# Mixer attention of the first block: new PSUM banks, steps and square-buffer slots for the per-head mean of squares

A Trainium2 kernel in raw Bass, reviewed for correctness before it was run.

## The reference

~~~python
import math
import jax, jax.numpy as jnp
from jax import lax
import numpy as np
D_MODEL = 1024
BATCH = 1
SEQ = 512
DEPTH = 2
POOL_WIDTH = D_MODEL // 4
FOURIER_WIDTH = D_MODEL // 4
ATTN_WIDTH = D_MODEL // 2
POOL_WINDOWS = (2, 4, 8, 16)
N_POOL_GROUPS = len(POOL_WINDOWS)
POOL_GROUP_DIM = POOL_WIDTH // N_POOL_GROUPS
N_FOURIER_GROUPS = 4
FOURIER_GROUP_DIM = FOURIER_WIDTH // N_FOURIER_GROUPS
ATTN_HEADS = 4
ATTN_HEAD_DIM = ATTN_WIDTH // (2 * ATTN_HEADS)
ATTN_V_DIM = 2 * ATTN_HEAD_DIM
Q_BLOCK = 128
D_FF = 2816
IN_COLS = POOL_WIDTH + FOURIER_WIDTH + 3 * ATTN_WIDTH
NORM_EPS = 1e-6
def alibi_slopes(n_heads):
    return jnp.array([2.0 ** (-8.0 * (i + 1) / n_heads) for i in range(n_heads)], dtype=jnp.float32)
def lambda_init_fn(layer_idx):
    return 0.8 - 0.6 * math.exp(-0.3 * layer_idx)
def rmsnorm(x, g):
    xf = x.astype(jnp.float32)
    y = xf * lax.rsqrt(jnp.mean(xf * xf, axis=-1, keepdims=True) + NORM_EPS)
    return (y * g.astype(jnp.float32)).astype(x.dtype)
def swiglu(x, w_gate, w_up, w_down):
    return (jax.nn.silu(x @ w_gate) * (x @ w_up)) @ w_down
def pool_mixer(a, pool_w, pool_scale):
    B, S, _ = a.shape
    af = a.reshape(B, S, N_POOL_GROUPS, POOL_GROUP_DIM).astype(jnp.float32)
    prefix = jnp.concatenate(
        [jnp.zeros((B, 1, N_POOL_GROUPS, POOL_GROUP_DIM), jnp.float32), jnp.cumsum(af, axis=1)], axis=1)
    t = jnp.arange(S)
    outs = []
    for g, w in enumerate(POOL_WINDOWS):
        left = w // 2
        right = w - 1 - left
        hi = jnp.minimum(t + right + 1, S)
        lo = jnp.maximum(t - left, 0)
        pg = prefix[:, :, g]
        win_sum = jnp.take(pg, hi, axis=1) - jnp.take(pg, lo, axis=1)
        cnt = (hi - lo).astype(jnp.float32)[None, :, None]
        outs.append(win_sum / cnt - af[:, :, g])
    m = jnp.stack(outs, axis=2).astype(a.dtype)
    y = jnp.einsum('bsgc,gcd->bsgd', m, pool_w).reshape(B, S, POOL_WIDTH)
    return y * pool_scale
def fourier_mixer(f, fourier_w):
    B, S, _ = f.shape
    f4 = f.reshape(B, S, N_FOURIER_GROUPS, FOURIER_GROUP_DIM).astype(jnp.float32)
    y = jnp.real(jnp.fft.fft2(f4, axes=(1, 3), norm='ortho'))
    y = y.astype(f.dtype).reshape(B, S, FOURIER_WIDTH)
    return y @ fourier_w
def diff_attention(q, k, v, lam, lam_init, head_norm):
    B, S = q.shape[0], q.shape[1]
    n_blk = S // Q_BLOCK
    scale = ATTN_HEAD_DIM ** -0.5
    slopes = alibi_slopes(ATTN_HEADS)
    kpos = jnp.arange(S, dtype=jnp.float32)
    qb = q.reshape(B, n_blk, Q_BLOCK, ATTN_HEADS, 2, ATTN_HEAD_DIM).transpose(1, 0, 2, 3, 4, 5)
    def one_block(args):
        q_blk, i = args
        qpos = (i * Q_BLOCK + jnp.arange(Q_BLOCK)).astype(jnp.float32)
        bias = -slopes[:, None, None] * jnp.abs(qpos[:, None] - kpos[None, :])
        s = jnp.einsum('bqhjd,bkhjd->bhjqk', q_blk, k).astype(jnp.float32) * scale + bias[None, :, None]
        p = jax.nn.softmax(s, axis=-1)
        attn = p[:, :, 0] - lam.astype(jnp.float32) * p[:, :, 1]
        return jnp.einsum('bhqk,bkhe->bqhe', attn.astype(v.dtype), v)
    o = lax.map(one_block, (qb, jnp.arange(n_blk)))
    o = o.transpose(1, 0, 2, 3, 4).reshape(B, S, ATTN_HEADS, ATTN_V_DIM)
    o = rmsnorm(o, head_norm.reshape(ATTN_HEADS, ATTN_V_DIM)) * (1.0 - lam_init)
    return o.reshape(B, S, ATTN_WIDTH)
def first_inputs(seed: int = 0) -> dict:
    key = jax.random.key(seed)
    ks = jax.random.split(key, 24)
    f32 = jnp.float32
    def nrm(k, shape, fan_in):
        return jax.random.normal(k, shape, f32) * (fan_in ** -0.5)
    def gain(k, shape):
        return 1.0 + 0.05 * jax.random.normal(k, shape, f32)
    return {
        "x": jax.random.normal(ks[0], (BATCH, SEQ, D_MODEL), f32),
        "ffn1_norm": gain(ks[1], (DEPTH, D_MODEL)),
        "ffn1_w_gate": nrm(ks[2], (DEPTH, D_MODEL, D_FF), D_MODEL),
        "ffn1_w_up": nrm(ks[3], (DEPTH, D_MODEL, D_FF), D_MODEL),
        "ffn1_w_down": nrm(ks[4], (DEPTH, D_FF, D_MODEL), D_FF),
        "mix_norm": gain(ks[5], (DEPTH, D_MODEL)),
        "w_in": nrm(ks[6], (DEPTH, D_MODEL, IN_COLS), D_MODEL),
        "pool_w": nrm(ks[7], (DEPTH, N_POOL_GROUPS, POOL_GROUP_DIM, POOL_GROUP_DIM), POOL_GROUP_DIM),
        "pool_scale": gain(ks[8], (DEPTH, POOL_WIDTH)),
        "fourier_w": nrm(ks[9], (DEPTH, FOURIER_WIDTH, FOURIER_WIDTH), FOURIER_WIDTH),
        "lam_q1": 0.1 * jax.random.normal(ks[10], (DEPTH, ATTN_HEAD_DIM), f32),
        "lam_k1": 0.1 * jax.random.normal(ks[11], (DEPTH, ATTN_HEAD_DIM), f32),
        "lam_q2": 0.1 * jax.random.normal(ks[12], (DEPTH, ATTN_HEAD_DIM), f32),
        "lam_k2": 0.1 * jax.random.normal(ks[13], (DEPTH, ATTN_HEAD_DIM), f32),
        "attn_head_norm": gain(ks[14], (DEPTH, ATTN_WIDTH)),
        "w_out": nrm(ks[15], (DEPTH, D_MODEL, D_MODEL), D_MODEL),
        "ffn2_norm": gain(ks[16], (DEPTH, D_MODEL)),
        "ffn2_w_gate": nrm(ks[17], (DEPTH, D_MODEL, D_FF), D_MODEL),
        "ffn2_w_up": nrm(ks[18], (DEPTH, D_MODEL, D_FF), D_MODEL),
        "ffn2_w_down": nrm(ks[19], (DEPTH, D_FF, D_MODEL), D_FF),
        "final_norm": gain(ks[20], (D_MODEL,)),
    }
def first_block(x, ffn1_norm, ffn1_w_gate, ffn1_w_up, ffn1_w_down, mix_norm, w_in, pool_w, pool_scale,
              fourier_w, lam_q1, lam_k1, lam_q2, lam_k2, attn_head_norm, w_out,
              ffn2_norm, ffn2_w_gate, ffn2_w_up, ffn2_w_down, final_norm):
    B, S, _ = x.shape
    c0 = POOL_WIDTH
    c1 = c0 + FOURIER_WIDTH
    c2 = c1 + ATTN_WIDTH
    c3 = c2 + ATTN_WIDTH
    for l in range(DEPTH):
        h = rmsnorm(x, ffn1_norm[l])
        x = x + 0.5 * swiglu(h, ffn1_w_gate[l], ffn1_w_up[l], ffn1_w_down[l])
        h = rmsnorm(x, mix_norm[l])
        p = h @ w_in[l]
        a = p[..., :c0]
        f = p[..., c0:c1]
        q = p[..., c1:c2].reshape(B, S, ATTN_HEADS, 2, ATTN_HEAD_DIM)
        k = p[..., c2:c3].reshape(B, S, ATTN_HEADS, 2, ATTN_HEAD_DIM)
        v = p[..., c3:].reshape(B, S, ATTN_HEADS, ATTN_V_DIM)
        lam_init = lambda_init_fn(l)
        lam = (jnp.exp(jnp.sum(lam_q1[l].astype(jnp.float32) * lam_k1[l].astype(jnp.float32)))
               - jnp.exp(jnp.sum(lam_q2[l].astype(jnp.float32) * lam_k2[l].astype(jnp.float32)))
               + lam_init)
        y_pool = pool_mixer(a, pool_w[l], pool_scale[l])
        y_four = fourier_mixer(f, fourier_w[l])
        y_attn = diff_attention(q, k, v, lam, lam_init, attn_head_norm[l]).astype(x.dtype)
        y = jnp.concatenate([y_pool, y_four, y_attn], axis=-1) @ w_out[l]
        x = x + y
        h = rmsnorm(x, ffn2_norm[l])
        x = x + 0.5 * swiglu(h, ffn2_w_gate[l], ffn2_w_up[l], ffn2_w_down[l])
    return rmsnorm(x, final_norm)
HEAD_DIM = 64
N_HEADS_MOBA = 6
N_HEADS_DIL = 6
N_HEADS_MEM = 4
D_MOBA = N_HEADS_MOBA * HEAD_DIM
D_DIL = N_HEADS_DIL * HEAD_DIM
D_MEM = N_HEADS_MEM * HEAD_DIM
D_MIX = D_MOBA + D_DIL + D_MEM
D_IN = 4 * D_MOBA + 4 * D_DIL + 2 * D_MEM
N_MEM = 256
MOBA_BLOCK = 256
MOBA_TOPK = 3
MOBA_Q_CHUNK = 32
DIL_PATTERNS = ((128, 1), (512, 4), (2048, 16))
ROPE_THETA = 10000.0
EPS = 1e-6
def rms_norm(x, g):
    xf = x.astype(jnp.float32)
    y = xf * lax.rsqrt(jnp.mean(xf * xf, axis=-1, keepdims=True) + EPS)
    return (y * g.astype(jnp.float32)).astype(x.dtype)
def rope(x):
    T = x.shape[2]
    half = HEAD_DIM // 2
    inv = ROPE_THETA ** (-jnp.arange(half, dtype=jnp.float32) / half)
    ang = jnp.arange(T, dtype=jnp.float32)[:, None] * inv[None, :]
    cos, sin = jnp.cos(ang), jnp.sin(ang)
    x1 = x[..., :half].astype(jnp.float32)
    x2 = x[..., half:].astype(jnp.float32)
    out = jnp.concatenate([x1 * cos - x2 * sin, x2 * cos + x1 * sin], axis=-1)
    return out.astype(x.dtype)
def to_heads(t, n):
    B, T, _ = t.shape
    return t.reshape(B, T, n, HEAD_DIM).transpose(0, 2, 1, 3)
def from_heads(t):
    B, H, T, dh = t.shape
    return t.transpose(0, 2, 1, 3).reshape(B, T, H * dh)
def moba_attention(q, k, v):
    B, H, T, dh = q.shape
    nb = -(-T // MOBA_BLOCK)
    Tp = nb * MOBA_BLOCK
    pad = ((0, 0), (0, 0), (0, Tp - T), (0, 0))
    q, k, v = jnp.pad(q, pad), jnp.pad(k, pad), jnp.pad(v, pad)
    kb = k.reshape(B, H, nb, MOBA_BLOCK, dh)
    vb = v.reshape(B, H, nb, MOBA_BLOCK, dh)
    k_mean = jnp.mean(kb.astype(jnp.float32), axis=3)
    topk = min(MOBA_TOPK, nb - 1)
    n_chunks = Tp // MOBA_Q_CHUNK
    q_chunks = q.reshape(B, H, n_chunks, MOBA_Q_CHUNK, dh).transpose(2, 0, 1, 3, 4)
    b_ix = jnp.arange(B)[:, None, None, None]
    h_ix = jnp.arange(H)[None, :, None, None]
    scale = dh ** -0.5
    def one_chunk(args):
        ci, qc = args
        start = ci * MOBA_Q_CHUNK
        c = start // MOBA_BLOCK
        q_pos = start + jnp.arange(MOBA_Q_CHUNK)
        k_pos = c * MOBA_BLOCK + jnp.arange(MOBA_BLOCK)
        own_k = lax.dynamic_index_in_dim(kb, c, axis=2, keepdims=False)
        own_v = lax.dynamic_index_in_dim(vb, c, axis=2, keepdims=False)
        s_own = jnp.einsum('bhqd,bhkd->bhqk', qc, own_k).astype(jnp.float32) * scale
        s_own = jnp.where(k_pos[None, :] <= q_pos[:, None], s_own, -jnp.inf)
        if topk == 0:
            p = jax.nn.softmax(s_own, axis=-1).astype(vb.dtype)
            return jnp.einsum('bhqk,bhkd->bhqd', p, own_v)
        gate = jnp.einsum('bhqd,bhnd->bhqn', qc.astype(jnp.float32), k_mean)
        gate = jnp.where(jnp.arange(nb) < c, gate, -jnp.inf)
        _, idx = lax.top_k(gate, topk)
        valid = idx < c
        sel_k = kb[b_ix, h_ix, idx]
        sel_v = vb[b_ix, h_ix, idx]
        s_sel = jnp.einsum('bhqd,bhqnkd->bhqnk', qc, sel_k).astype(jnp.float32) * scale
        s_sel = jnp.where(valid[..., None], s_sel, -jnp.inf)
        s_sel = s_sel.reshape(B, H, MOBA_Q_CHUNK, topk * MOBA_BLOCK)
        p = jax.nn.softmax(jnp.concatenate([s_own, s_sel], axis=-1), axis=-1).astype(vb.dtype)
        p_own = p[..., :MOBA_BLOCK]
        p_sel = p[..., MOBA_BLOCK:].reshape(B, H, MOBA_Q_CHUNK, topk, MOBA_BLOCK)
        return (jnp.einsum('bhqk,bhkd->bhqd', p_own, own_v)
                + jnp.einsum('bhqnk,bhqnkd->bhqd', p_sel, sel_v))
    out = lax.map(one_chunk, (jnp.arange(n_chunks, dtype=jnp.int32), q_chunks))
    return out.transpose(1, 2, 0, 3, 4).reshape(B, H, Tp, dh)[:, :, :T]
def dilated_attention(q, k, v):
    B, H, T, dh = q.shape
    scale = dh ** -0.5
    outs, lses = [], []
    for window, dil in DIL_PATTERNS:
        W = window // dil
        n = -(-T // (W * dil))
        L = n * W * dil
        pad = ((0, 0), (0, 0), (0, L - T), (0, 0))
        def split(t):
            return jnp.pad(t, pad).reshape(B, H, n, W, dil, dh).transpose(0, 1, 4, 2, 3, 5)
        qs, ks, vs = split(q), split(k), split(v)
        prev = ((0, 0), (0, 0), (0, 0), (1, 0), (0, 0), (0, 0))
        k_cat = jnp.concatenate([jnp.pad(ks, prev)[:, :, :, :-1], ks], axis=4)
        v_cat = jnp.concatenate([jnp.pad(vs, prev)[:, :, :, :-1], vs], axis=4)
        s = jnp.einsum('bhrnqd,bhrnkd->bhrnqk', qs, k_cat).astype(jnp.float32) * scale
        i = jnp.arange(W)[:, None]
        j = jnp.arange(2 * W)[None, :]
        band = (j >= i) & (j <= i + W)
        first = (jnp.arange(n)[:, None, None] > 0) | (j[None] >= W)
        s = jnp.where(band[None] & first, s, -jnp.inf)
        lse = jax.nn.logsumexp(s, axis=-1)
        p = jnp.exp(s - lse[..., None]).astype(v.dtype)
        o = jnp.einsum('bhrnqk,bhrnkd->bhrnqd', p, v_cat)
        outs.append(o.transpose(0, 1, 3, 4, 2, 5).reshape(B, H, L, dh)[:, :, :T])
        lses.append(lse.transpose(0, 1, 3, 4, 2).reshape(B, H, L)[:, :, :T])
    w = jax.nn.softmax(jnp.stack(lses, axis=0), axis=0)
    o_all = jnp.stack(outs, axis=0).astype(jnp.float32)
    return jnp.einsum('pbht,pbhtd->bhtd', w, o_all).astype(q.dtype)
def memory_attention(q, k, v):
    s = jnp.einsum('bhqd,bhkd->bhqk', q, k).astype(jnp.float32) * (HEAD_DIM ** -0.5)
    p = jax.nn.softmax(s, axis=-1).astype(v.dtype)
    return jnp.einsum('bhqk,bhkd->bhqd', p, v)
def hybrid_layer(x, mem, norm_g, w_in, w_out, mem_norm_g, w_mem_kv, qk_g):
    h = rms_norm(x, norm_g)
    proj = jnp.einsum('btd,de->bte', h, w_in)
    sizes = [D_MOBA] * 4 + [D_DIL] * 4 + [D_MEM] * 2
    cuts = [int(c) for c in np.cumsum(sizes)[:-1]]
    a_q, a_k, a_v, a_g, b_q, b_k, b_v, b_g, m_q, m_g = jnp.split(proj, cuts, axis=-1)
    qa = rope(rms_norm(to_heads(a_q, N_HEADS_MOBA), qk_g[0]))
    ka = rope(rms_norm(to_heads(a_k, N_HEADS_MOBA), qk_g[1]))
    oa = from_heads(moba_attention(qa, ka, to_heads(a_v, N_HEADS_MOBA)))
    qb = rope(rms_norm(to_heads(b_q, N_HEADS_DIL), qk_g[2]))
    kb = rope(rms_norm(to_heads(b_k, N_HEADS_DIL), qk_g[3]))
    ob = from_heads(dilated_attention(qb, kb, to_heads(b_v, N_HEADS_DIL)))
    mkv = jnp.einsum('bmd,de->bme', rms_norm(mem, mem_norm_g), w_mem_kv)
    m_k, m_v = jnp.split(mkv, 2, axis=-1)
    qm = rms_norm(to_heads(m_q, N_HEADS_MEM), qk_g[4])
    km = rms_norm(to_heads(m_k, N_HEADS_MEM), qk_g[5])
    om = from_heads(memory_attention(qm, km, to_heads(m_v, N_HEADS_MEM)))
    y = jnp.concatenate([oa * jax.nn.silu(a_g), ob * jax.nn.silu(b_g), om * jax.nn.silu(m_g)], axis=-1)
    return x + jnp.einsum('bte,ed->btd', y, w_out)
def second_inputs(seed: int = 0) -> dict:
    key = jax.random.key(seed)
    ks = jax.random.split(key, 10)
    f32 = jnp.float32
    x = jax.random.normal(ks[0], (BATCH, SEQ, D_MODEL), f32)
    mem = jax.random.normal(ks[1], (BATCH, N_MEM, D_MODEL), f32)
    norm_g = 1.0 + 0.02 * jax.random.normal(ks[2], (DEPTH, D_MODEL), f32)
    w_in = jax.random.normal(ks[3], (DEPTH, D_MODEL, D_IN), f32) * D_MODEL ** -0.5
    w_out = jax.random.normal(ks[4], (DEPTH, D_MIX, D_MODEL), f32) * (D_MIX ** -0.5) / math.sqrt(2 * DEPTH)
    mem_norm_g = 1.0 + 0.02 * jax.random.normal(ks[5], (DEPTH, D_MODEL), f32)
    w_mem_kv = jax.random.normal(ks[6], (DEPTH, D_MODEL, 2 * D_MEM), f32) * D_MODEL ** -0.5
    qk_g = 1.0 + 0.02 * jax.random.normal(ks[7], (DEPTH, 6, HEAD_DIM), f32)
    return {"x": x, "mem": mem, "norm_g": norm_g, "w_in": w_in, "w_out": w_out,
            "mem_norm_g": mem_norm_g, "w_mem_kv": w_mem_kv, "qk_g": qk_g}
def second_block(x, mem, norm_g, w_in, w_out, mem_norm_g, w_mem_kv, qk_g):
    for layer in range(DEPTH):
        x = hybrid_layer(x, mem, norm_g[layer], w_in[layer], w_out[layer],
                         mem_norm_g[layer], w_mem_kv[layer], qk_g[layer])
    return x
def setup_inputs(seed=0):
    out = dict(first_inputs(seed))
    for name, value in second_inputs(seed + 1).items():
        if name != "x":
            out[name + "_2"] = value
    return out
def reference(
    x, ffn1_norm, ffn1_w_gate, ffn1_w_up, ffn1_w_down, mix_norm, w_in, pool_w, pool_scale,
    fourier_w, lam_q1, lam_k1, lam_q2, lam_k2, attn_head_norm, w_out, ffn2_norm, ffn2_w_gate,
    ffn2_w_up, ffn2_w_down, final_norm, mem_2, norm_g_2, w_in_2, w_out_2, mem_norm_g_2,
    w_mem_kv_2, qk_g_2,
):
    x = first_block(
        x, ffn1_norm, ffn1_w_gate, ffn1_w_up, ffn1_w_down, mix_norm, w_in, pool_w, pool_scale,
        fourier_w, lam_q1, lam_k1, lam_q2, lam_k2, attn_head_norm, w_out, ffn2_norm,
        ffn2_w_gate, ffn2_w_up, ffn2_w_down, final_norm,
    )
    return second_block(
        x, mem_2, norm_g_2, w_in_2, w_out_2, mem_norm_g_2, w_mem_kv_2, qk_g_2,
    )
_drawn_inputs = setup_inputs
def setup_inputs(seed=0):
    import zlib
    import numpy as np
    out = dict(_drawn_inputs(seed))
    spreads = {}
    factors = {'mem_2': 2.718, 'norm_g_2': 8.0, 'mem_norm_g_2': 8.0, 'qk_g_2': 8.0}
    for name, (base, spread) in spreads.items():
        noise = np.random.default_rng([zlib.crc32(name.encode()), seed]).standard_normal(out[name].shape)
        drawn = base * np.exp(spread * noise) if base else spread * noise
        out[name] = __import__('jax').numpy.asarray(drawn.astype(out[name].dtype))
    for name, factor in factors.items():
        out[name] = (out[name] * factor).astype(out[name].dtype)
    return out
~~~

## The kernel before

This version passed the check below.

Parts that the change does not touch are left out, as marked.

~~~python
from contextlib import ExitStack
import math
import numpy as np
import concourse.bass as bass
from concourse import mybir
F32 = mybir.dt.float32
F32R = mybir.dt.float32r
ALU = mybir.AluOpType
ACT = mybir.ActivationFunctionType
AX_X = mybir.AxisListType.X
P = 128
D = 1024
T = 512
KB = D // P
TB = T // P
LAYERS = 2
FF = 2816
FB = FF // P
PANEL = 2048
LO_PARTS = 4
EPS = 1e-6
MASKED = -1e30
UP_PANELS = FB
DOWN_PANELS = FB // 2
FFN_PANELS = UP_PANELS + DOWN_PANELS
MIX_PANELS = 12
OUT_PANELS = 4
LAYER1_PANELS = 2 * FFN_PANELS + MIX_PANELS + OUT_PANELS
GROUPS = 8
LAYER2_PANELS = 2 * GROUPS + OUT_PANELS
BASE2 = LAYERS * LAYER1_PANELS
ALL_PANELS = BASE2 + LAYERS * LAYER2_PANELS
SPARE_PANELS = 2
DOWN_ORDER = [4, 5, 6, 7, 0, 1, 2, 3]
DONE_ORDER = [0, 1, 4, 6, 7, 5, 2, 3]
WARM = 6
X_PAIRS = [0, 4, 6, 2]
SUM_BANK = 4
HEADS1 = 4
UNITS1 = HEADS1 * TB
SLOPES = [2.0 ** (-8.0 * (i + 1) / HEADS1) for i in range(HEADS1)]
PAD = 8
WINDOWS = (2, 4, 8, 16)
TOE = 2 * T - P
G_FFN1, G_MIX, G_FFN2, G_POOL, G_HEAD, G_KEEP, G_LAM, NV1 = 0, 8, 16, 24, 26, 30, 31, 32
G_NORM, G_MEM, G_QK, NV2 = 0, 8, 16, 32
C_ID, C_MEAN, C_HALF, C_HEAD = range(4)
NC = 4 * P + 1
MIX_ORDER = (
    [("a", c, 0) for c in range(2)]
    + [("f", c, 1 if c else None) for c in range(2)]
    + [("q", c, 2 + c // 2 if c % 2 else None) for c in range(4)]
    + [("fc", t, 4 if t == 3 else None) for t in range(4)]
    + [("k", c, 5 + c // 2 if c % 2 else None) for c in range(4)]
    + [("v", t, 8 if t == 3 else None) for t in range(4)]
    + [("yf", c, 10 if c else None) for c in range(2)]
    + [("pool", c, None) for c in range(2)]
    + [("four", c, 11 if c else None) for c in range(2)]
)
BEFORE1 = 20
MIX_UNITS = [(kind, c, i % 4 if i < BEFORE1 else 2 + c, ends) for i, (kind, c, ends) in enumerate(MIX_ORDER)]
FILL_STEPS = {5: 20, 7: 21, 8: 22, 9: 23, 10: 24, 11: 25}
NORM_STEPS = {UNITS1 + 1: 0, UNITS1 + 2: 1, UNITS1 + 4: 2, UNITS1 + 7: 3}
WHOLE = ("q", "k", "v")
NORMED = ("a", "f")
NU = len(MIX_UNITS)
NORMED_BEFORE = [sum(u[0] in NORMED for u in MIX_UNITS[:i]) for i in range(NU + 1)]
SPLIT_BEFORE = [sum(u[0] not in WHOLE for u in MIX_UNITS[:i]) for i in range(NU + 1)]
READY_BEFORE = [sum(u[3] is None for u in MIX_UNITS[:i]) for i in range(NU + 1)]
READY1 = READY_BEFORE[NU]
STEPS = 8
MEM_UNITS = 2 * TB
GROUP_PAIRS = GROUPS - 2
UNITS2 = MEM_UNITS + GROUP_PAIRS * TB
class Stage:
    def __init__(self, l, gi, branch):
        self.l, self.gi, self.branch = l, gi, branch
        self.memory = branch is None
        self.last = gi == GROUPS - 1
        if self.memory:
            self.every, self.widths = 1, [256] * MEM_UNITS
            self.u0, self.outs0 = UNITS2 * l, GROUPS * l
        else:
            self.every, self.widths = 2, [P * (b + 1) for b in range(TB)]
            self.u0 = UNITS2 * l + MEM_UNITS + TB * (gi - 2)
            self.outs0 = GROUPS * l + gi
LAG_ATT = 1
LAG_TR = 2
LAG_OUT = 3
LAG_Y = 4
Y_ORDER = [6, 7, 0, 1, 2, 3, 4, 5]
def lagged(here, before, s, lag):
    i = s - lag
    stage = here if i >= 0 else before
    i %= STEPS
    if stage is None or s - lag >= STEPS or i % stage.every:
        return None
    return stage, i // stage.every
def ends_group(u):
    return u % TB == TB - 1
def run_stages(l, step, producer, last=None, tail=None):
    before = None
    for gi in range(1, GROUPS):
        here = Stage(l, gi, None if gi == 1 else (gi - 2) // 3)
        produce = producer(l, gi) if gi + 1 < GROUPS else last
        for s in range(STEPS):
            step(here, before, s, produce)
# ... lines 108 to 110 left out
def shape_constants():
# ... lines 112 to 115 left out
    consts[:, C_HALF * P:(C_HALF + 1) * P] = (i[:, None] // 64 == i[None] // 64) / 64.0
    consts[:, C_HEAD * P:(C_HEAD + 1) * P] = 1.0 / P
    consts[:, NC - 1] = EPS
    lag = i[:, None] + (T - P) - np.arange(TOE)[None]
# ... lines 120 to 148 left out
def build(nc, x, mem, stream, vecs, consts, dist, masks, recip, rope, out):
    ctx = ExitStack()
    with ctx:
        def sb(name, shape, dt=F32, stack=ctx):
            return stack.enter_context(nc.sbuf_tensor(name, shape, dt))
        def sem(name):
            return ctx.enter_context(nc.semaphore(name))
# ... lines 156 to 164 left out
        mix = ExitStack()
        q_sb = sb("q_sb", [P, HEADS1, T], F32, mix)
        k_sb = sb("k_sb", [P, HEADS1, T], F32, mix)
        v_sb = sb("v_sb", [P, TB, 512], F32, mix)
        fc_hi = sb("fc_hi", [P, TB, 512], F32R, mix)
# ... lines 170 to 173 left out
        m_lo = sb("m_lo", [P, 2, T], F32R, mix)
        bias = sb("bias", [P, 2, TOE], F32, mix)
        dist_sb = sb("dist_sb", [P, TOE], F32, mix)
        prob1 = sb("prob1", [P, 2, 2, T], F32, mix)
# ... lines 178 to 222 left out
        eps2 = sb("eps2", [P, T])
        sq = sb("sq", [P, 2, T])
        ms = sb("ms", [P, 2, T])
        guess = sb("guess", [P, 2, T])
        newt = sb("newt", [P, 2, T])
# ... lines 228 to 233 left out
        tick = sb("tick", [P, 2])
        eps = cst[:, NC - 1:NC]
        def const(i):
            return cst[:, i * P:(i + 1) * P]
        ps = ctx.enter_context(nc.psum_tensor("ps", [P, 8, 512], F32))
# ... lines 239 to 271 left out
        unit_hi = sem("unit_hi")
        unit_lo = sem("unit_lo")
        pooled = sem("pooled")
        bias_ready = sem("bias_ready")
# ... lines 276 to 358 left out
        def _(pe):
# ... lines 360 to 367 left out
            def first_panel(n, p, s):
# ... lines 369 to 379 left out
                pe.wait_ge(square_sum, n + 1)
                pe.matmul(ps[:, SUM_BANK, :], const(C_MEAN), sq[:, 0, :], start=True, stop=True).then_inc(mean_ready, 1)
            def up(p, c, s):
                panel(p)
# ... lines 384 to 402 left out
            def feed_forward(n, F, p0, odd):
# ... lines 404 to 409 left out
                if n == 0:
                    two_up(1)
                    pe.wait_ge(mem_sq, 2)
                    pe.matmul(ps[:, 5, 0:256], const(C_MEAN), mem_sqs[:, 0, 0:256],
                              start=True, stop=True).then_inc(mem_sum, 1)
                with pe.Fori(2 if n == 0 else 1, FB // 2) as i:
# ... lines 416 to 442 left out
            def mixer1(l, n, p0):
                lo0 = NU * l
                def finish(i, mm):
                    mm.then_inc(unit_ready if MIX_UNITS[i][3] is None else panel_done, 1)
                def free_bank(i):
                    pe.wait_ge(unit_lo, lo0 + i - 3)
                def feature_major(i, j):
                    w = [t[:, (j + 1) % 2, :].rearrange("p (k g n) -> p k g n", k=KB, g=2) for t in (w_hi, w_lo)]
# ... lines 451 to 463 left out
                for tb in range(TB):
                    mm = pe.transpose(ps[:, SUM_BANK, P * tb:P * tb + P], guess[:, 0, P * tb:P * tb + P],
                                      const(C_ID))
                mm.then_inc(rstd_turned, 1)
                for j in (2, 3):
# ... lines 469 to 505 left out
                def fill(s):
# ... lines 507 to 511 left out
                    elif s < 10:
                        c = s - 8
                        if c == 0:
                            part(p0 + 11, 1)
                        pe.wait_ge(unit_lo, lo0 + 21 + c)
                        pe.wait_ge(pooled, 2 * l + c + 1)
                        w = slice(512 + P * c, 512 + P * c + P)
                        mm = three(ps[:, 2 + c, :], w_hi[:, 0, w], w_lo[:, 0, w],
                                   m_hi[:, c, :], m_lo[:, c, :], True, True)
                    elif s < 12:
                        c = s - 10
                        pe.wait_ge(unit_lo, lo0 + 23 + c)
                        for k in range(2):
                            w = slice(256 * k + P * c, 256 * k + P * c + P)
                            mm = three(ps[:, 2 + c, :], w_hi[:, 0, w], w_lo[:, 0, w],
                                       f_hi[:, k, :], f_lo[:, k, :], k == 0, k == 1)
                    elif s >= UNITS1:
                        if s == UNITS1:
                            panel(p0 + MIX_PANELS)
                            pe.wait_ge(s_max, 2 * (u0 + UNITS1))
                            pe.wait_ge(unit_lo, lo0 + NU)
                        for k in range(s - UNITS1, KB - 1 if s == UNITS1 + 5 else s - UNITS1 + 1):
                            if k >= 4:
                                pe.wait_ge(s_y, HEADS1 * l + k - 3)
                            for g in range(2):
                                project(0, g, 1, k, k)
                        if s == UNITS1 + 5:
                            panel(p0 + MIX_PANELS + 1)
                            for g in range(2):
                                if g:
                                    pe.wait_ge(s_oms, HEADS1 * (l + 1))
                                for k in range(KB - 1):
                                    project(1, g, 0, k, k)
                    if s in FILL_STEPS:
                        finish(FILL_STEPS[s], mm)
                pe.wait_ge(unit_lo, lo0 + BEFORE1)
                u0 = UNITS1 * l
                for s in range(UNITS1 + 6):
                    if s < UNITS1:
                        h, b = units1[s]
                        for j in range(2):
                            if s >= 1:
                                pe.wait_ge(s_max, 2 * (u0 + s) + j - 1)
                            r, c = slice(64 * j, 64 * j + 64), slice(P * b, P * b + P)
                            mm = pe.matmul(ps[:, j, :], q_sb[r, h, c], k_sb[r, h, :], start=True, stop=True)
                            mm.then_inc(s_scores, 1)
                    if 3 <= s <= UNITS1 + 2:
                        u = s - 3
                        pe.wait_ge(s_att, u0 + u + 1)
                        if u >= 2:
                            pe.wait_ge(s_thi, u0 + u - 1)
                        for kb in range(TB):
                            mm = pe.transpose(ps[:, 4 + u % 2, P * kb:P * kb + P],
                                              att1[:, u % 2, P * kb:P * kb + P], const(C_ID))
                        mm.then_inc(s_tr, 1)
                    if s >= 5 and (s - 5) % 2 == 1 and s - 5 < UNITS1:
                        h, b = units1[s - 5]
                        pe.wait_ge(s_thi, u0 + s - 4)
                        if h and b == 1:
                            pe.wait_ge(s_oms, HEADS1 * l + h)
                        q = slice(P * (b - 1), P * (b + 1))
                        for kb in range(TB):
                            c = slice(P * h, P * h + P)
                            mm = pe.matmul(ps[:, 6 + h % 2, q], v_sb[:, kb, c], at_sb[:, kb, q],
                                           start=kb == 0, stop=kb == TB - 1)
                        mm.then_inc(s_o, 1)
                    if s >= 6 and (s - 6) % TB == TB - 1 and s - 6 < UNITS1:
                        h = (s - 6) // TB
                        pe.wait_ge(s_osq, HEADS1 * l + h + 1)
                        if h:
                            pe.wait_ge(s_oraw, (HEADS1 - 1) * l + h)
                        pe.matmul(ps[:, 7 - h % 2, :], const(C_HEAD), sq[:, 0, :],
                                  start=True, stop=True).then_inc(s_osum, 1)
                    fill(s)
                project_out(p0 + MIX_PANELS, 1, lambda k: pe.wait_ge(s_y, HEADS1 * l + k - 3),
                            begun=(KB - 1, KB - 1, 0, 0), frees=True)
            def chunk_slices(s):
                return [t[:, s, :].rearrange("p (k g n) -> p k g n", k=KB, g=2) for t in (w_hi, w_lo)]
            def mem_chunk(c, p, act_hi, act_lo, width):
                w = chunk_slices(c // 2)
                for k in range(KB):
                    if c % 2 == 0 and k % 2 == 0:
                        part(p + c // 2, k // 2)
                    mm = three(ps[:, c, 0:width], w[0][:, k, c % 2, :], w[1][:, k, c % 2, :],
                               act_hi[:, k, :], act_lo[:, k, :], k == 0, k == KB - 1)
                mm.then_inc(panel_done if c % 2 else chunk_ready, 1)
            def head_mean(G, j, width):
                pe.wait_ge(hn_in, 2 * G + j + 1)
                pe.matmul(ps[:, 5 + 2 * j, 0:width], const(C_HALF), sq[:, j, 0:width],
                          start=True, stop=True).then_inc(hn_mm, 1)
            def scores(stage, u):
                b, w = u % TB, slice(0, stage.widths[u])
                c = slice(P * b, P * b + P)
                for h in range(2):
                    r = slice(64 * h, 64 * h + 64)
                    if stage.memory:
                        q, k = mq[r, u // TB, c], km[r, u // TB, w]
                    else:
                        q, k = qk[r, 0, c], qk[r, 1, w]
                    mm = pe.matmul(ps[:, h, w], q, k, start=True, stop=True)
                return mm
            def outputs(stage, u):
                kbs = 2 if stage.memory else TB
                for kb in range(kbs):
                    for h in range(2):
                        r = slice(64 * h, 64 * h + 64)
                        if stage.memory:
                            c, v = slice(0, T), vm[:, kb, u // TB, h, r]
                        else:
                            c, v = slice(P * kb, T), vp[:, kb, h, r]
                        mm = pe.matmul(ps[r, 5, c], v, pt[:, h, kb, c], start=kb == 0, stop=kb == kbs - 1)
                return mm
            def attention_step(here, before, s, produce):
                unit = lagged(here, before, s, 0)
                if unit:
                    stage, u = unit
                    if s == 0 and not here.memory:
# ... lines 629 to 644 left out
                if unit:
# ... lines 646 to 651 left out
                    for h in range(2):
                        for kb in range(stage.widths[u] // P):
# ... lines 654 to 656 left out
                            else:
                                dst, src = ps[:, 2 + h, P * kb:P * kb + P], att2[:, h, P * kb:P * kb + P]
                            mm = pe.transpose(dst, src, const(C_ID))
                    mm.then_inc(t_tr, 1)
                if produce:
                    produce(s)
                if here and not here.memory and s == 3:
                    pe.wait_ge(v_in, 7 * here.l + here.gi)
                    pe.wait_ge(t_y, GROUPS * here.l + here.gi)
                    for tb in range(TB):
                        mm = pe.transpose(ps[:, 5, P * tb:P * tb + P],
                                          hraw[:, 0, P * tb:P * tb + P], const(C_ID))
                    mm.then_inc(v_tr, 1)
            def pieces(p, c, bank, ks):
# ... lines 671 to 678 left out
            def producer(l, gi):
                base = BASE2 + LAYER2_PANELS * l
                G = GROUPS * l + gi + 1
# ... lines 682 to 686 left out
                def mean(j):
                    pe.matmul(ps[:, 7, :], const(C_HALF), sq[:, j, :], start=True, stop=True).then_inc(hn_mm, 1)
                def step(s):
                    if gi == 1 and s == 0:
# ... lines 691 to 711 left out
            def stack2(l):
# ... lines 713 to 723 left out
                pe.wait_ge(square_sum, n + 1)
                mm = pe.matmul(ps[:, 6, :], const(C_MEAN), y[:, 0, :], start=True, stop=True)
                if l == 0:
                    mm = pe.matmul(ps[:, 4, :], const(C_MEAN), prob2[:, 1, :], start=True, stop=True)
                mm.then_inc(mean_ready, 1)
                mem_chunk(1, p0 + 2, h_hi, h_lo, T)
# ... lines 730 to 735 left out
                for c in range(2):
                    for tb in range(2):
                        mm = pe.transpose(ps[:, 4, 256 * tb + P * c:256 * tb + P * c + P],
                                          hraw[:, c, P * tb:P * tb + P], const(C_ID))
                mm.then_inc(v_tr, 1)
                mem_chunk(3, p0 + 2, h_hi, h_lo, T)
# ... lines 742 to 766 left out
            pe.wait_ge(lam_in, 1)
            pe.matmul(ps[:, 7, 0:4], newt[0:64, 0, 0:P], ms[0:64, 0, 0:4],
                      start=True, stop=True).then_inc(lam_mm, 1)
            pe.wait_ge(in_cst, 16)
# ... lines 771 to 779 left out
        def _(act):
# ... lines 781 to 788 left out
            def guesses(src, width, done):
                w = slice(0, width)
                act.activation(guess[:, 0, w], src, ACT.Abs_reciprocal_sqrt, bias=eps)
                act.activation(ms[:, 0, w], src, ACT.Identity, bias=eps)
                act.drain()
                act.activation(newt[:, 0, w], guess[:, 0, w], ACT.Square).then_inc(done, 1)
            def pair_guesses(width):
                w = slice(0, width)
                act.activation(guess[:, :, w], ms[:, :, w], ACT.Abs_reciprocal_sqrt)
                act.drain()
                act.activation(newt[:, :, w], guess[:, :, w], ACT.Square).then_inc(hn_guess, 1)
            def gain1(l, at):
                return v1_all[:, NV1 * l + at:NV1 * l + at + KB]
            def gained(n, gain, last_panel=None, odd=0, h_used=False, begin=False):
                def square(i):
                    slot = (sq[:, 0, :], sq[:, 1, :], hraw[:, 0, :], hraw[:, 1, :],
                            ps[:, 4, :], ps[:, 6, :], ps[:, 7, :], ps[:, 5, :])[i]
                    act.activation(slot, x_sb[:, DONE_ORDER[i], :], ACT.Square).then_inc(square_ready, 1)
                def high(i):
                    m = DONE_ORDER[i]
# ... lines 809 to 823 left out
                if begin:
                    split(1, 1)
                    act.wait_ge(lam_mm, 1)
                    act.activation(ms[:, 1, 8:12], ps[:, 7, 0:4], ACT.Exp).then_inc(lam_exp, 1)
                    act.drain()
                if last_panel is not None:
# ... lines 830 to 834 left out
            def gained2(n, gain, last_panel, h_used):
                def square(i):
                    act.activation(y[:, i, :], x_sb[:, DONE_ORDER[i], :], ACT.Square).then_inc(square_ready, 1)
                def high(i):
                    m = DONE_ORDER[i]
# ... lines 840 to 852 left out
            def feed_forward(F, p0, odd, before_two=False):
# ... lines 854 to 858 left out
                if F == 0:
                    two_silu(0)
                    act.wait_ge(in_two, 16)
                    act.activation(mem_sqs[:], mem_sb[:], ACT.Square).then_inc(mem_sq, 1)
                    two_silu(1)
                    two_silu(2)
                    act.wait_ge(mem_sum, 1)
                    act.activation(guess[:, 1, 0:256], ps[:, 5, 0:256], ACT.Abs_reciprocal_sqrt, bias=eps)
                    act.activation(ms[:, 1, 0:256], ps[:, 5, 0:256], ACT.Identity, bias=eps)
                    act.drain()
                    act.activation(newt[:, 1, 0:256], guess[:, 1, 0:256], ACT.Square).then_inc(mem_guess, 1)
                with act.Fori(3 if F == 0 else 0, FB // 2) as i:
                    two_silu(i)
                pd = p0 + UP_PANELS
                for d in range(DOWN_PANELS - 1):
                    split_after(pd + d, (odd + d) % 2)
                    if before_two and d == 7:
                        load_memory()
                        act.dma_start(mask[:].rearrange("p a n -> p (a n)"), masks).then_inc(in_two, 16)
                        act.dma_start(rope_sb[:].rearrange("p a n -> p (a n)"), rope).then_inc(in_two, 16)
            def mixer1(l, p0):
                act.dma_start(dist_sb[:], dist).then_inc(in_mix, 16)
                act.dma_start(rec_sb[:].rearrange("p a n -> p (a n)"), recip).then_inc(in_mix, 16)
                def unit_high(i):
                    kind, c, bank, ends = MIX_UNITS[i]
                    if kind in NORMED:
                        act.wait_ge(unit_in, NORMED_BEFORE[NU] * l + NORMED_BEFORE[i + 1])
                    elif ends is None:
                        act.wait_ge(unit_ready, READY1 * l + READY_BEFORE[i + 1])
                    else:
                        act.wait_ge(panel_done, p0 + ends + 1)
                    src, scale = hraw[:, i % 2, :] if kind in NORMED else ps[:, bank, :], 1.0
                    if kind == "a":
                        dst = apad[:, c, PAD:PAD + T]
                    elif kind in ("f", "yf"):
                        dst = f_hi[:, c, :]
                    elif kind == "fc":
                        dst = fc_hi[:, c, :]
                    elif kind == "four":
                        dst = h_hi[:, 2 + c, :]
                    else:
                        dst, scale = h_hi[:, c, :], gain1(l, G_POOL)[:, c:c + 1]
                    act.activation(dst, src, ACT.Copy, scale=scale).then_inc(unit_hi, 1)
                for i in range(BEFORE1):
                    kind, c, bank, ends = MIX_UNITS[i]
                    if (kind, c) == ("v", 0):
                        split_after(p0 + 7, 0)
                    if ends is not None and (kind, c) != ("a", 1):
                        split_after(p0 + ends, (ends + 1) % 2)
                    if kind not in WHOLE:
                        unit_high(i)
                def head_bias(h):
                    if h >= 2:
                        act.wait_ge(s_max, 2 * (UNITS1 * l + TB * (h - 1)))
                    act.activation(bias[:, h % 2, :], dist_sb[:], ACT.Copy, scale=SLOPES[h]).then_inc(bias_ready, 1)
                def head_mean(h):
                    act.wait_ge(s_osum, HEADS1 * l + h + 1)
                    if h >= 2:
                        act.wait_ge(s_y, HEADS1 * l + h - 1)
                    act.activation(ms[:, h % 2, :], ps[:, 7 - h % 2, :], ACT.Identity, bias=eps).then_inc(s_oms, 1)
                def head_guess(h):
                    act.drain()
                    act.activation(guess[:, h % 2, :], ms[:, h % 2, :], ACT.Abs_reciprocal_sqrt)
                    act.drain()
                    act.activation(newt[:, h % 2, :], guess[:, h % 2, :], ACT.Square).then_inc(s_oguess, 1)
                u0 = UNITS1 * l
                act.wait_ge(in_mix, 32 * l + 32)
                head_bias(0)
                act.wait_ge(unit_lo, NU * l + BEFORE1)
                for s in range(UNITS1 + 7):
                    if s - 1 in FILL_STEPS:
                        unit_high(FILL_STEPS[s - 1])
                    if s >= 6 and (s - 6) % TB == TB - 1 and s - 6 < UNITS1:
                        h = (s - 6) // TB
                        act.wait_ge(s_o, 2 * (HEADS1 * l + h + 1))
                        act.activation(sq[:, 0, :], ps[:, 6 + h % 2, :], ACT.Square).then_inc(s_osq, 1)
                    if s >= 7 and (s - 7) % TB == TB - 1 and s - 7 < UNITS1:
                        h = (s - 7) // TB
                        if h != 2:
                            head_mean(h)
                        if h > 2:
                            head_guess(h)
                    if s < UNITS1:
                        for j in range(2):
                            act.wait_ge(s_max, 2 * (u0 + s) + j + 1)
                            ins = act.activation(prob1[:, s % 2, j, :], prob1[:, s % 2, j, :], ACT.Exp, scale=-1.0,
                                                 bias=nmx[:, s % 2, j:j + 1], accum_out=ssum[:, s % 2, j:j + 1])
                        ins.then_inc(s_exp, 1)
                        if s % TB == 0 and s // TB + 1 < HEADS1:
                            head_bias(s // TB + 1)
                    if 3 <= s <= UNITS1 + 2:
                        u = s - 3
                        h, b = units1[u]
                        act.wait_ge(s_tr, u0 + u + 1)
                        if b % 2 == 0 and h:
                            act.wait_ge(s_o, 2 * (HEADS1 * l + h) - 1 + b // 2)
                        act.activation(at_sb[:, :, P * b:P * b + P],
                                       ps[:, 4 + u % 2, :].rearrange("p (k n) -> p k n", k=TB),
                                       ACT.Copy).then_inc(s_thi, 1)
                    if s == UNITS1 + 1:
                        head_guess(0)
                    if s == UNITS1 + 2:
                        head_guess(1)
                        head_mean(2)
                        head_guess(2)
                    if s - 1 in FILL_STEPS:
                        ends = MIX_UNITS[FILL_STEPS[s - 1]][3]
                        if ends is not None:
                            split_after(p0 + ends, (ends + 1) % 2)
                    if s == 4:
                        split_after(p0 + 9, 0)
                for j in range(OUT_PANELS - 1):
                    split_after(p0 + MIX_PANELS + j, (j + 1) % 2)
            def head_norm_in(j, bank, width, gain):
                w = slice(0, width)
                g = v2_all[:, bass.ds(gain, 1)]
                act.activation(xs[:, j, w], ps[:, bank, w], ACT.Copy, scale=g)
                act.activation(sq[:, j, w], ps[:, bank, w], ACT.Square).then_inc(hn_in, 1)
            def mean_square(i, j, bank, width):
                w = slice(0, width)
                act.wait_ge(hn_mm, i + 1)
                act.activation(ms[:, j, w], ps[:, bank, w], ACT.Identity, bias=eps).then_inc(hn_ms, 1)
            def query_out(l, gi):
                G = GROUPS * l + gi
                act.wait_ge(chunk_ready, 2 * G + 1)
                act.activation(sq[:, 0, :], ps[:, 6, :], ACT.Square).then_inc(hn_in, 1)
                act.wait_ge(hn_out, G)
                act.activation(xs[:, 0, :], ps[:, 6, :], ACT.Copy,
                               scale=v2_all[:, bass.ds(NV2 * l + G_QK + 2 * gi, 1)]).then_inc(xs_ready, 1)
            def key_out(l, gi):
                p = BASE2 + LAYER2_PANELS * l + 2 * gi
                act.wait_ge(panel_done, p + 1)
                act.activation(xs[:, 1, :], ps[:, 4, :], ACT.Copy,
                               scale=v2_all[:, bass.ds(NV2 * l + G_QK + 2 * gi + 1, 1)]).then_inc(xs_ready, 1)
                act.activation(sq[:, 1, :], ps[:, 4, :], ACT.Square).then_inc(hn_in, 1)
                split(p + 2, 0)
            def second_split(l, gi):
# ... lines 996 to 998 left out
            def attention_step(here, before, s, produce):
# ... lines 1000 to 1024 left out
                if unit:
                    stage, u = unit
                    act.wait_ge(t_max, stage.u0 + u + 1)
                    for h in range(2):
# ... lines 1029 to 1033 left out
                        ins = act.activation(prob2[:, h, w], src, ACT.Exp, scale=1.0 if stage.memory else -1.0,
                                             bias=nmx[:, u % 2, h:h + 1],
                                             accum_out=ssum[:, u % 2, h:h + 1])
                    ins.then_inc(t_exp, 1)
# ... lines 1038 to 1061 left out
            def stack2(l):
# ... lines 1063 to 1089 left out
                act.drain()
                act.activation(y[:, 2:4 - l, :], att2[:, n, :], ACT.Square).then_inc(scale_guess, 1)
                act.wait_ge(panel_done, p0 + 3)
                head_norm_in(1, 1, T, qk + 3)
# ... lines 1094 to 1130 left out
        def _(dve):
            rstd = guess[:, 0, :]
            def newton(width, slots=1, first=0):
                at = (slice(None), slice(first, first + slots), slice(0, width))
                dve.scalar_tensor_tensor(out=newt[at], in0=ms[at], scalar=0.5, in1=newt[at], op0=ALU.mult, op1=ALU.mult)
                dve.drain()
                dve.scalar_tensor_tensor(out=guess[at], in0=newt[at], scalar=1.5, in1=guess[at],
# ... lines 1138 to 1147 left out
            def add_squares(n):
                dve.wait_ge(square_ready, 8 * n + KB)
                dve.tensor_tensor(sq[:], ps[:, 4:6, :], sq[:], ALU.add)
                dve.tensor_tensor(ps[:, 6:8, :], ps[:, 6:8, :], hraw[:], ALU.add)
                dve.drain()
                dve.tensor_tensor(sq[:, 0, :], ps[:, 6, :], sq[:, 0, :], ALU.add)
                dve.tensor_tensor(ps[:, 7, :], ps[:, 7, :], sq[:, 1, :], ALU.add)
                dve.drain()
                dve.tensor_tensor(sq[:, 0, :], ps[:, 7, :], sq[:, 0, :], ALU.add).then_inc(square_sum, 1)
            def add_squares2(n, weighted):
                def add(out, i, acc, w):
# ... lines 1159 to 1186 left out
            def feed_forward(n, F, p0, o0, next_n, next_gain):
                dve.wait_ge(guess_ready, n + 1)
                newton(T)
                def two_gated(i):
                    for e in range(2):
                        dve.wait_ge(panel_done, p0 + 2 * i + e + 1)
                        c = bass.ds(2 * i + e, 1)
                        dve.tensor_tensor(hraw[:, e, :], ps[:, 2 * e, :], rstd, ALU.mult).then_inc(gate_in, 1)
                        dve.tensor_tensor(sq[:, e, :], ps[:, 2 * e + 1, :], rstd, ALU.mult).then_inc(gate_up_out, 1)
                        dve.drain()
                        dve.wait_ge(silu_ready, FB * F + 2 * i + e + 1)
# ... lines 1198 to 1200 left out
                        dve.drain()
                        remainder(hid_lo[:, c, :], sq[:, e:e + 1, :], hid_hi[:, c, :]).then_inc(hid_ready, 1)
                if n == 0:
                    two_gated(0)
# ... lines 1205 to 1262 left out
            def mixer1(l, n, p0):
# ... lines 1264 to 1275 left out
                def unit_whole(i):
# ... lines 1277 to 1281 left out
                    else:
                        ins = dve.scalar_tensor_tensor(out=(q_sb if kind == "q" else k_sb)[:, c, :], in0=src,
                                                       scalar=-0.125 if kind == "q" else 1.0,
                                                       in1=rstd, op0=ALU.mult, op1=ALU.mult)
                    ins.then_inc(unit_lo, 1)
                def unit_low(i):
                    kind, c, bank, ends = MIX_UNITS[i]
                    src = ps[:, bank, :]
                    if kind in NORMED:
# ... lines 1291 to 1294 left out
                        dve.drain()
                    dve.wait_ge(unit_hi, SPLIT_BEFORE[NU] * l + SPLIT_BEFORE[i + 1])
                    if kind == "a":
                        ins = dve.memset(tick[:], 0.0)
# ... lines 1299 to 1304 left out
                    else:
                        ins = dve.scalar_tensor_tensor(out=h_lo[:, c, :], in0=src,
                                                       scalar=v1_all[:, NV1 * l + G_POOL + c:NV1 * l + G_POOL + c + 1],
                                                       in1=h_hi[:, c, :].bitcast(F32), op0=ALU.mult, op1=ALU.subtract)
                    ins.then_inc(unit_lo, 1)
                for i in range(BEFORE1):
                    kind, c, bank, ends = MIX_UNITS[i]
# ... lines 1312 to 1322 left out
                for s in range(UNITS1 + 8):
                    if s < UNITS1:
                        h, b = units1[s]
                        if b == 0:
                            dve.wait_ge(bias_ready, HEADS1 * l + h + 1)
                        if s >= 2:
                            dve.wait_ge(s_att, u0 + s - 1)
# ... lines 1330 to 1350 left out
                    if s >= 6 and (s - 6) % TB == TB - 1 and s - 6 < UNITS1 - TB:
                        h = (s - 6) // TB
                        dve.wait_ge(s_osq, HEADS1 * l + h + 1)
                        dve.tensor_copy(q_sb[:, h, :], ps[:, 6 + h % 2, :]).then_inc(s_oraw, 1)
                    if s in NORM_STEPS:
                        h = NORM_STEPS[s]
                        dve.wait_ge(s_oguess, HEADS1 * l + h + 1)
                        newton(T, first=h % 2)
                        src = q_sb[:, h, :] if h < HEADS1 - 1 else ps[:, 6 + h % 2, :]
# ... lines 1360 to 1375 left out
            def attention_step(here, before, s, produce):
# ... lines 1377 to 1398 left out
                if here and s == 4 and not here.last:
                    G = GROUPS * here.l + here.gi + 1
# ... lines 1401 to 1431 left out
            def head_ms(i, j, bank):
                dve.wait_ge(hn_mm, i + 1)
                dve.tensor_tensor(ms[:, j, :], ps[:, bank, :], eps2[:], ALU.add).then_inc(hn_ms, 1)
            def producer(l, gi):
                G = GROUPS * l + gi + 1
# ... lines 1437 to 1522 left out
            dve.wait_ge(in_small, 16)
            dve.tensor_tensor(ms[0:64, 0, 0:4], lam_sb[:, 0:4], lam_sb[:, 4:8], ALU.mult).then_inc(lam_in, 1)
            for i, m in enumerate(DONE_ORDER):
                dve.wait_ge(in_x[X_PAIRS.index(m // 2 * 2)], 16)
# ... lines 1527 to 1555 left out
def blocks(w, cols):
    r, n = w.shape
    return w.reshape(r // P, P, n // cols, cols).transpose(2, 1, 0, 3).reshape(n // cols, P, -1)
def weight_stream(inp, const):
    out = np.zeros((ALL_PANELS + SPARE_PANELS, P, PANEL), np.float32)
    at = 0
# ... lines 1562 to 1600 left out
def kernel(**inputs):
# ... lines 1602 to 1626 left out
    args = [nc.dram_tensor(f"in_{k}", a.shape, mybir.dt.from_np(a.dtype), kind="ExternalInput").ap()
            for k, a in arrays.items()]
    args.append(nc.dram_tensor("out_x", (P, KB, T), F32, kind="ExternalOutput").ap())
# ... lines 1630 to 1635 left out
~~~

## The change

The head norm needs a mean of squares, which PE produced in bank 6 or 7, the banks that also hold the attention outputs, so the next head's output matmuls waited until ACT had read that mean. The change moves the four means to banks 2 and 3, which the pool and Fourier fill units leave free after step 11, and gives them their own schedule in `MEAN_STEPS`. The squares alternate between the two slots of `sq`, so one head's squares need not wait for the previous head's mean. The output matmuls now wait only for the square and the raw copy of the head two places back, which are the readers of their bank.

~~~diff
--- before.py
+++ after.py
@@ -58,8 +58,10 @@
     + [("four", c, 11 if c else None) for c in range(2)]
 )
 BEFORE1 = 20
 MIX_UNITS = [(kind, c, i % 4 if i < BEFORE1 else 2 + c, ends) for i, (kind, c, ends) in enumerate(MIX_ORDER)]
+MEAN_STEPS = {UNITS1 - 4: 0, UNITS1 - 2: 1, UNITS1 + 1: 2, UNITS1 + 5: 3}
+MEAN_BANKS = (2, 3, 2, 3)
 FILL_STEPS = {5: 20, 7: 21, 8: 22, 9: 23, 10: 24, 11: 25}
 NORM_STEPS = {UNITS1 + 1: 0, UNITS1 + 2: 1, UNITS1 + 4: 2, UNITS1 + 7: 3}
 WHOLE = ("q", "k", "v")
 NORMED = ("a", "f")
@@ -566,22 +568,25 @@
                         mm.then_inc(s_tr, 1)
                     if s >= 5 and (s - 5) % 2 == 1 and s - 5 < UNITS1:
                         h, b = units1[s - 5]
                         pe.wait_ge(s_thi, u0 + s - 4)
-                        if h and b == 1:
-                            pe.wait_ge(s_oms, HEADS1 * l + h)
+                        if h >= 2 and b == 1:
+                            pe.wait_ge(s_osq, HEADS1 * l + h - 1)
+                            pe.wait_ge(s_oraw, (HEADS1 - 1) * l + h - 1)
                         q = slice(P * (b - 1), P * (b + 1))
                         for kb in range(TB):
                             c = slice(P * h, P * h + P)
                             mm = pe.matmul(ps[:, 6 + h % 2, q], v_sb[:, kb, c], at_sb[:, kb, q],
                                            start=kb == 0, stop=kb == TB - 1)
                         mm.then_inc(s_o, 1)
-                    if s >= 6 and (s - 6) % TB == TB - 1 and s - 6 < UNITS1:
-                        h = (s - 6) // TB
+                    if s in MEAN_STEPS:
+                        h = MEAN_STEPS[s]
                         pe.wait_ge(s_osq, HEADS1 * l + h + 1)
-                        if h:
-                            pe.wait_ge(s_oraw, (HEADS1 - 1) * l + h)
-                        pe.matmul(ps[:, 7 - h % 2, :], const(C_HEAD), sq[:, 0, :],
+                        if h < 2:
+                            pe.wait_ge(unit_lo, lo0 + NU - 1 + h)
+                        if h >= 2:
+                            pe.wait_ge(s_oms, HEADS1 * l + h - 1)
+                        pe.matmul(ps[:, MEAN_BANKS[h], :], const(C_HEAD), sq[:, h % 2, :],
                                   start=True, stop=True).then_inc(s_osum, 1)
                     fill(s)
                 project_out(p0 + MIX_PANELS, 1, lambda k: pe.wait_ge(s_y, HEADS1 * l + k - 3),
                             begun=(KB - 1, KB - 1, 0, 0), frees=True)
@@ -914,9 +919,9 @@
                 def head_mean(h):
                     act.wait_ge(s_osum, HEADS1 * l + h + 1)
                     if h >= 2:
                         act.wait_ge(s_y, HEADS1 * l + h - 1)
-                    act.activation(ms[:, h % 2, :], ps[:, 7 - h % 2, :], ACT.Identity, bias=eps).then_inc(s_oms, 1)
+                    act.activation(ms[:, h % 2, :], ps[:, MEAN_BANKS[h], :], ACT.Identity, bias=eps).then_inc(s_oms, 1)
                 def head_guess(h):
                     act.drain()
                     act.activation(guess[:, h % 2, :], ms[:, h % 2, :], ACT.Abs_reciprocal_sqrt)
                     act.drain()
@@ -930,11 +935,13 @@
                         unit_high(FILL_STEPS[s - 1])
                     if s >= 6 and (s - 6) % TB == TB - 1 and s - 6 < UNITS1:
                         h = (s - 6) // TB
                         act.wait_ge(s_o, 2 * (HEADS1 * l + h + 1))
-                        act.activation(sq[:, 0, :], ps[:, 6 + h % 2, :], ACT.Square).then_inc(s_osq, 1)
-                    if s >= 7 and (s - 7) % TB == TB - 1 and s - 7 < UNITS1:
-                        h = (s - 7) // TB
+                        if h >= 2:
+                            act.wait_ge(s_osum, HEADS1 * l + h - 1)
+                        act.activation(sq[:, h % 2, :], ps[:, 6 + h % 2, :], ACT.Square).then_inc(s_osq, 1)
+                    if s - 1 in MEAN_STEPS:
+                        h = MEAN_STEPS[s - 1]
                         if h != 2:
                             head_mean(h)
                         if h > 2:
                             head_guess(h)
~~~

## The check

The check is the build for the chip, then a run in the instruction-level simulator with its race detector on. The run must end, and the outputs must be finite and agree with the reference within bounds. The ways it can end:

A. it passes
B. a data race: two accesses to the same memory (SBUF, PSUM or DRAM) that nothing orders, a PSUM bank conflict among them
C. a semaphore race: a wait that different increments can meet, or an increment or clear that is not ordered with a wait and can change what the wait sees
D. deadlock or hang: instructions wait on each other for ever, whether the build finds the cycle, the simulator stops, or the run times out
E. NaN or inf turns up in an output or on the way
F. wrong values: finite, but they differ from the reference by more than the check allows
G. a read of memory that was never written or still holds another tile's data, or an access out of bounds
H. the build refuses the kernel: no space, an operand or instruction that the hardware rules do not allow, or a check of the builder such as low-precision accumulation
I. the chip stops the program with an error

## The review, before the run

The constants resolve to `MEAN_STEPS = {12: 0, 14: 1, 17: 2, 21: 3}`. PE runs steps 0 to 21 and ACT runs 0 to 22, so PE issues four means per layer. ACT reads them at steps 13, 15, 18 and 22, with head 2 still handled in the `UNITS1 + 2` branch. `s_osum` and `s_oms` still gain four per layer, in head order.

**Banks 2 and 3 against the fill units.**
- Units 24 and 25 are the last fill users, in banks 2 and 3, issued at steps 10 and 11.
- Mean 0 waits for `unit_lo` at `lo0 + 25`, so unit 24 is finished. Mean 1 waits for `lo0 + 26`, so unit 25 is finished.
- DVE's `unit_low` itself waits on `unit_hi`, so ACT's read of the bank is covered too.
- Mean 2 reuses bank 2 after `s_oms >= 4l+1`. Mean 3 reuses bank 3 after `4l+2`. These are exactly the reads of means 0 and 1.

**Deadlock.**
- Mean 0 at step 12 needs unit 24 from step 10. That lag of two steps already exists: the `four` fill at step 10 waits for unit 22 from step 8.
- Scores of step 12 are issued before this wait, so DVE can reach its own step 12.
- Mean 2 at step 17 needs ACT's square 2. That needs `s_o` from PE step 16 and the long-finished mean 0.
- Mean 3 needs square 3, which needs `s_o` from step 20 and `s_osum >= 4l+2` from step 14. No cycle appears.

**Banks 6 and 7.**
- Head 1's output at step 10 no longer waits. Bank 7 now has no earlier user in this mixer; its last readers, in `add_squares`, precede `square_sum`, on which PE waited.
- Heads 2 and 3 wait for `s_osq` at `4l+h-1` and `s_oraw` at `3l+h-1`. These cover head h-2's square and its copy to `q_sb`.
- DVE's copy waits on `s_osq`, so ACT and DVE never read the bank together.

**The dropped `s_oraw >= 3l+3` wait.** The old mean 3 in bank 6 carried it. Panel 1 of the out-projection begins at step 21, and its `if g: pe.wait_ge(s_oms, HEADS1 * (l + 1))` together with `DONE_ORDER` implies banks 4 and 6 there.
- The copy of head 2 out of bank 6 is at DVE step 17, ahead of that step's norm 0, whose `newton` contains a drain.
- PE waits for `s_y >= 4l+3` at k=6 before that projection, and `s_oms >= 4l+4` itself depends on `s_y >= 4l+2`. Bank 6 is therefore still ordered.
- The `4l+4` wait also releases banks 2 and 3 before the later projection panels. Panel 0 appears to use banks 0 and 1, which fits its `s_max` wait.

**`sq`.**
- Square 2 overwrites slot 0 after `s_osum >= 4l+1`, and square 3 overwrites slot 1 after `4l+2`. Each is the mean that read that slot.
- Before the mixer, slot 1 was last read in `add_squares`, followed by a drain and `square_sum`.
- After the mixer, `gained` rewrites both slots on ACT, which has waited for `s_osum` 4l+4 in `head_mean(3)`.

**`ms`, `guess`, `newt`.** `head_mean(0)` and `head_mean(1)` run later than before but ahead of `head_guess` at steps 17 and 18. Reuse for heads 2 and 3 keeps the `s_y` waits.

**Shapes and numerics.** The matmul is still fp32, [128, 512] in one bank, with start and stop set. ACT reads the same `MEAN_BANKS[h]` that PE writes, so the arithmetic is unchanged.

**Least trusted place.** Slot 1 of `sq` was not written by the attention squares before. The DVE norm and softmax bodies are partly hidden. If one uses `sq[:, 1, :]` as scratch around steps 13 to 21, it would race with squares 1 or 3. Nothing visible shows that use; visible staging goes through `hraw`, `q_sb` and `newt`.

Chances: A 0.81, B 0.09, C 0.01, D 0.03, E 0.01, F 0.03, G 0.01, H 0.01, I 0.00.

Forecast: A.

## The result

The version passed the check. It also gave the right result on a Trainium2 chip.

## Which parts matter

Each of these was run through the same check:

- the change without its part at lines 570 to 571 (from `if h and b == 1:`) of the kernel before: deadlocked ("DeadlockException: Deadlock detected! / simulate(): machine quiescent with 53 timeline(s) still parked — deadlock: /   core 0 I-11235: parked on SemWait { wait: SyncWait { sync_type: semaphore, id: 141, ant_name: Some("s_scores"), wait_mode: sem_ge_imm, wait_value: Some(23), wait_reg: None }, receive_overhead_ns: 7 }")
- the change without its part at lines 578 to 583 (from `if s >= 6 and (s - 6) % TB == TB - 1 and s - 6 < UNITS1:`) of the kernel before: gave wrong values ("output 0 (1, 512, 1024): relative error 1.324e+00 (under 2e-2 is asked for); farthest at (0, 84, 422): -131.21218872070312 for 83.47676849365234")
- the change without its part at lines 934 to 936 (from `act.activation(sq[:, 0, :], ps[:, 6 + h % 2, :], ACT.Square).then_inc(`) of the kernel before: deadlocked ("DeadlockException: Deadlock detected! / simulate(): machine quiescent with 42 timeline(s) still parked — deadlock: /   core 0 I-11239: parked on SemWait { wait: SyncWait { sync_type: semaphore, id: 143, ant_name: Some("s_exp"), wait_mode: sem_ge_imm, wait_value: Some(11), wait_reg: None }, receive_overhead_ns: 11 }")

## Why

The version passed the check and gave the right result on the chip. `UNITS1` is 16, so `MEAN_STEPS` is {12: 0, 14: 1, 17: 2, 21: 3}. The step numbers below are trips of each engine's own `for s in range(...)` loop, counted for layer 0.

**Order of steps between PE and ACT.**
- ACT reads a mean one step after PE issues it, at steps 13, 15, 18 and 22. Head 2 goes through the `UNITS1 + 2` branch.
- Before mean 0, PE step 12 needs `s_thi` at 8, which is ACT step 10. It also needs `s_osq` at 1 (ACT step 9) and `unit_lo` at 25, whose last unit ACT handles at step 11. The ACT steps named all come before ACT step 13; the DVE step that raises `unit_lo` is not printed.
- The other means close the same way. Mean 2 needs the square of ACT step 17, and mean 3 that of ACT step 21.

The run without the ACT part moves `head_mean(0)` back to ACT step 10.
- ACT then waits there for `s_osum` at 1, ahead of its own step-10 `Exp` and its copy into `at_sb`.
- PE's mean stands at step 12, behind the transposes for u = 9, which wait for `s_thi` at 8. The eighth `s_thi` is that same ACT step-10 copy, so the two wait for each other.
- The printed wait for `s_exp` at 11 fits, since ACT had issued ten in steps 0 to 9.

**Bank 7 for head 1.** The new condition, `if h >= 2 and b == 1:`, lets head 1 start without a mean.
- With the old line, PE at step 10 waits for `s_oms` at 1. That increment follows the mean that PE itself issues at step 12, so PE waits for its own later instruction.
- The printed wait for `s_scores` at 23 agrees, because steps 0 to 10 give 22 scores.

For heads 2 and 3, `s_osq` at `h - 1` and `s_oraw` at `h - 1` name both readers of the head two places back.

**Producer and reader of the mean.** PE writes `MEAN_BANKS[h]` from `sq[:, h % 2, :]`. ACT squares into that slot and reads that bank. With PE's old block kept, the means went to banks 7 and 6 and always came from slot 0. ACT still read banks 2 and 3, where the visible code had last put the `four` units. That run ended with a relative error of 1.324e+00. Every count was still met, so nothing deadlocked.

**Banks 2 and 3, and slots of `sq`.** Units 24 and 25 are the last fills there. `unit_lo` at `lo0 + 25` and at `lo0 + 26` orders means 0 and 1 after them. Means 2 and 3 wait for `s_oms` at 1 and 2. Squares 2 and 3 wait for `s_osum` at 1 and 2, so each slot's earlier mean has read it.

**Bank 6 before the output projection.** The old mean's `s_oraw` wait is gone. At step 21 PE waits for `s_y` at 3 when k is 6, and head 2's normalised output is computed from the `q_sb` copy taken out of bank 6.

**Not settled.** Each run restored a whole old part. None removed only the `unit_lo`, `s_oms`, `s_osum`, `s_osq` or `s_oraw` waits, so the need for each is read from the code, not run. Parts of the DVE loop and `project` are left out. For those, the clean pass with the race detector is the evidence. No run shows whether the change is faster.

## On a chip

By the Trainium skill's page "PSUM — Partial Sum Buffer", two engines on one bank and quadrant at once raise an error and can return wrong data, so the moved means depend on their waits holding under the chip's own timing. In the code, `dve.wait_ge(s_osq, HEADS1 * l + h + 1)` keeps DVE's copy behind ACT's square of the same bank. The chip run, stated in the result, gave the right values; how much timing margin it had is not shown.

## The review in hindsight

The forecast was right. Two steps decided it: the table of who last used banks 2 and 3, with units 24 and 25 matched to `unit_lo` at 25 and 26, and the match of the two waits for heads 2 and 3 to the two readers of their bank. The handling of the dropped `s_oraw` wait was also sound, since it found `s_y >= 4l+3` at k=6.

One real gap is in the deadlock section. It followed the waits in front of PE's means, but not what ACT holds up while it waits for `s_osum` in `head_mean`. For means 0 and 1 ACT then still owes its `Exp` and its `at_sb` copy for that step. The run without the ACT part deadlocked, and its printed wait for `s_exp` at 11 fits that place. Comparing, for each mean, the last ACT step that PE needs first with the ACT step that reads the mean (11 and 13 for mean 0) was the missing check; the shipped version passed.

The place named as least trusted, slot 1 of `sq`, raised no race.

## What to carry to other kernels

When one engine's step in a pipelined loop is moved, check whether its reader must move with it, and compare step numbers on both in-order engines. The reader must not block ahead of work that the writer needs to reach its step; two of the runs above deadlocked this way or on an engine's own later instruction. When a result moves to another bank or slot, change the writer and the reader together, because satisfied counts do not show a mismatch: one run met every wait and gave wrong values.
